# A change to a kernel

A Trainium2 kernel in Tile. Each change is traced through the code before it is run; then its result is given, and at the end why.

## The inputs

From the reference program:

~~~python
D_MODEL = 1024
BATCH = 1
SEQ = 256
DEPTH = 2
GRID_W = 64
CTX_LEN = 256
N_MIXERS = 2
RET_HEADS = 4
RET_QK_DIM = D_MODEL // RET_HEADS
RET_V_DIM = 2 * D_MODEL // RET_HEADS
RET_CHUNK = 128
NAT_HEAD_DIM = 32
NAT_HEADS = D_MODEL // NAT_HEAD_DIM
NAT_WIN_ROWS = 8
NAT_WIN_COLS = 16
MLP_HIDDEN = 4 * D_MODEL
ROPE_BASE = 10000.0
LN_EPS = 1e-5
DN_ALPHA = (2.0 * DEPTH) ** 0.25
DN_BETA = (8.0 * DEPTH) ** -0.25
N_RET_LAYERS = (DEPTH + 1) // 2
N_NAT_LAYERS = DEPTH // 2
kernel_name = 'hybrid_retention_natten_dit'
_drawn_inputs = setup_inputs
def setup_inputs(seed: int = 0) -> dict:
    key = jax.random.key(seed)
    ks = jax.random.split(key, 17)
    f32 = jnp.float32
    def nrm(k, shape, scale):
        return jax.random.normal(k, shape, f32) * scale
    qk_w = RET_HEADS * RET_QK_DIM
    v_w = RET_HEADS * RET_V_DIM
    base_decay = jnp.log(-jnp.log(1.0 - 2.0 ** (-5.0 - jnp.arange(RET_HEADS, dtype=f32))))
    return {
        'x': nrm(ks[0], (BATCH, SEQ, D_MODEL), 1.0),
        'c': nrm(ks[1], (BATCH, D_MODEL), 1.0),
        'ctx': nrm(ks[2], (BATCH, CTX_LEN, D_MODEL), 1.0),
        'c_ctx': nrm(ks[3], (D_MODEL,), 1.0),
        'ada_w': nrm(ks[4], (DEPTH, D_MODEL, 6 * D_MODEL), 0.5 * D_MODEL ** -0.5),
        'ada_b': nrm(ks[5], (DEPTH, 6 * D_MODEL), 0.02),
        'ret_w_in': nrm(ks[6], (N_RET_LAYERS, D_MODEL, 2 * qk_w + 2 * v_w), D_MODEL ** -0.5),
        'ret_w_o': nrm(ks[7], (N_RET_LAYERS, v_w, D_MODEL), DN_BETA * v_w ** -0.5),
        'ret_decay': base_decay + nrm(ks[8], (N_RET_LAYERS, 2, RET_HEADS), 0.1),
        'nat_w_in': nrm(ks[9], (N_NAT_LAYERS, D_MODEL, 3 * D_MODEL), D_MODEL ** -0.5),
        'nat_w_o': nrm(ks[10], (N_NAT_LAYERS, D_MODEL, D_MODEL), DN_BETA * D_MODEL ** -0.5),
        'nat_rpb': nrm(ks[11], (N_NAT_LAYERS, NAT_HEADS, 2 * NAT_WIN_ROWS - 1, 2 * NAT_WIN_COLS - 1), 0.1),
        'mlp_w1': nrm(ks[12], (DEPTH, D_MODEL, MLP_HIDDEN), D_MODEL ** -0.5),
        'mlp_w2': nrm(ks[13], (DEPTH, MLP_HIDDEN, D_MODEL), DN_BETA * MLP_HIDDEN ** -0.5),
        'ln_g': 1.0 + nrm(ks[14], (DEPTH, 2, D_MODEL), 0.02),
        'ln_b': nrm(ks[15], (DEPTH, 2, D_MODEL), 0.02),
    }
def setup_inputs(seed=0):
    import zlib
    import numpy as np
    out = dict(_drawn_inputs(seed))
    spreads = {}
    factors = {'ada_b': 3.274, 'nat_rpb': 64.0}
    for name, (base, spread) in spreads.items():
        noise = np.random.default_rng([zlib.crc32(name.encode()), seed]).standard_normal(out[name].shape)
        drawn = base * np.exp(spread * noise) if base else spread * noise
        out[name] = jnp.asarray(drawn.astype(out[name].dtype))
    for name, factor in factors.items():
        out[name] = (out[name] * factor).astype(out[name].dtype)
    return out
~~~

## The kernel

This version passes the check below. Parts that the changes do not touch are left out, as marked.

~~~python
import math
from contextlib import ExitStack
import numpy as np
import concourse.bass as bass
import concourse.tile as tile
from concourse import mybir
from concourse._compat import with_exitstack
F32 = mybir.dt.float32
F32R = mybir.dt.float32r
AF = mybir.ActivationFunctionType
ALU = mybir.AluOpType
PSUM = bass.MemoryType.PSUM
DRAM = bass.MemoryType.DRAM
P = 128
D = 1024
KC = D // P
NT = 512
NLAT = 256
GRID_W = 64
# ... lines 20 to 49 left out
    row = np.arange(NLAT // GRID_W).astype(f)
    col = np.arange(GRID_W).astype(f)
    inv2 = inv[p % 64]
    for nm, ax in (("row", row), ("col", col)):
# ... lines 54 to 63 left out
        self.tc, self.engine, self.on = tc, engine, on
# ... lines 65 to 94 left out
):
    nc = tc.nc
    pe, act, dve, pool, sp = (
        InOrder(tc, getattr(nc, e), e in PIN)
        for e in ("tensor", "scalar", "vector", "gpsimd", "sync")
    )
    ec = ctx.enter_context
    WB = 5
    cpool = ec(tc.tile_pool(name="cpool", bufs=1))
    rawp = ec(tc.tile_pool(name="rawp", bufs=4))
    hip = ec(tc.tile_pool(name="hip", bufs=WB))
    lop = ec(tc.tile_pool(name="lop", bufs=WB))
    smp = ec(tc.tile_pool(name="smp", bufs=4))
    scp = ec(tc.tile_pool(name="scp", bufs=8))
    arena = ec(tc.tile_pool(name="arena", bufs=1))
    dram = ec(tc.tile_pool(name="dram", bufs=1, space=DRAM))
    psp = ec(tc.tile_pool(name="psp", bufs=8, space=PSUM))
    uid = [0]
    def nm(s):
        uid[0] += 1
        return f"{s}_{uid[0]}"
    def bank(s="ps"):
        return psp.tile([P, 512], F32, tag="ps", name=nm(s))
    def slot(i, shape, dt, s):
        return arena.tile(shape, dt, tag=f"s{i}", name=nm(s))
    def scr(s, dt=F32):
        return scp.tile([P, 512], dt, tag="scr", name=nm(s))
    def tsl(t):
        return slice(t * P, (t + 1) * P)
    def split(raw_ap, hi_ap, lo_ap, eng=None):
        act.copy(out=hi_ap, in_=raw_ap)
        (eng or dve).tensor_sub(out=lo_ap, in0=raw_ap, in1=hi_ap.bitcast(F32))
    def mm3(o, a, b, start, stop):
        (ah, al), (bh, bl) = a, b
        pe.matmul(o, lhsT=ah, rhs=bh, start=start, stop=False)
        pe.matmul(o, lhsT=ah, rhs=bl, start=False, stop=False)
        pe.matmul(o, lhsT=al, rhs=bh, start=False, stop=stop)
# ... lines 132 to 185 left out
    def take(n, ahead=WB):
        first = taken[0]
        while len(units) < min(first + max(n, ahead), len(specs)):
            src, k, ncol = specs[len(units)]
            raw = rawp.tile([P, k, ncol], F32, tag="raw", name=nm("raw"))
            sp.dma_start(out=raw[:], in_=src.rearrange("(k p) n -> p k n", p=P))
            hi = hip.tile([P, k, ncol], F32R, tag="hi", name=nm("hi"))
            lo = lop.tile([P, k, ncol], F32R, tag="lo", name=nm("lo"))
            split(raw[:], hi[:], lo[:])
            units.append((hi, lo))
        taken[0] = first + n
        return units[first : first + n]
    cst = cpool.tile([P, CONSTS.shape[1]], F32, tag="cst", name="cst")
    crow = cpool.tile([96, P], F32, tag="crow", name="crow")
    sp.dma_start(out=crow[0:8, :], in_=c.rearrange("a (k p) -> (a k) p", p=P))
    act.dma_start(out=crow[8:16, :], in_=c_ctx.rearrange("(k p) -> k p", p=P))
    sp.dma_start(out=cst[:], in_=consts)
    act.dma_start(out=crow[16:48, :], in_=ln_g.rearrange("l i (k p) -> (l i k) p", p=P))
    act.dma_start(out=crow[48:80, :], in_=ln_b.rearrange("l i (k p) -> (l i k) p", p=P))
    def cv(name, p0=0, p1=P):
        o, w = CONST_COLS[name]
        return cst[p0:p1, o : o + w]
    ident = cv("ident")
    lnT = cpool.tile([P, 2, 2, 2, KC], F32, tag="lnT", name="lnT")
    cT = cpool.tile([P, KC, 16, 2], F32, tag="cT", name="cT")
    scol = cpool.tile([P, 2, KC], F32, tag="scol", name="scol")
# ... lines 212 to 225 left out
    RR = [cpool.tile([P, 2, D], F32, tag=f"R{t}", name=f"R{t}") for t in range(2)]
    R = [RR[t // 2][:, t % 2, :] for t in range(4)]
# ... lines 228 to 230 left out
    onecol = cpool.tile([P, 33], F32, tag="onecol", name="onecol")
    pool.memset(onecol[:], 0.0)
    pool.memset(onecol[:, 1:2], 1.0)
    mods = {}
    grow = {}
    for l in range(2):
        for w in range(2):
            mods[l, w] = cpool.tile([P, 2, KC, 2], F32, tag=f"mod{l}{w}", name=f"mod{l}{w}")
            grow[l, w] = dram.tile([2, D], F32, tag=f"grow{l}{w}", name=f"grow{l}{w}")
    def ada_load(l, k, offs):
        raw = rawp.tile([P, 2, 512], F32, tag="raw", name=nm("rawa"))
        w_ap = ada_w[l]
        sp.dma_start(
            out=raw[:],
            in_=bass.AP(
                w_ap.tensor,
                w_ap.offset + k * P * 6 * D + offs[0],
                [[6 * D, P], [offs[1] - offs[0], 2], [1, 512]],
            ),
        )
        return raw
    def ada_quarter_load(i, ss):
        raws = []
        for kh in range(2):
            raw = slot(ss[kh], [P, 2, 4, 256], F32, "rawq")
            for s in range(2):
                w_ap = ada_w[0][512 * kh : 512 * kh + 512, s * D + 256 * i : s * D + 256 * i + 256]
                sp.dma_start(out=raw[:, s], in_=w_ap.rearrange("(k p) n -> p k n", p=P))
            raws.append(raw)
        return raws
    def ada_bias(l, offs, nb):
        brow = smp.tile([P, 256], F32, tag="brow", name=nm("brow"), bufs=1)
        ab = ada_b[l]
        for i in range(2):
            sp.dma_start(
                out=brow[64 * i : 64 * i + 64, :nb],
                in_=bass.AP(ab.tensor, ab.offset + offs[i], [[nb, 2], [0, 32], [1, nb]]),
            )
        return brow
    def ada_mm(pr, k, nb, rhs):
        lhsT = cT[:, k, :, :].rearrange("p a t -> p (a t)")
        for j in range(4):
            pe.matmul(
                pr[32 * j : 32 * j + 32, 0:nb],
                lhsT=lhsT,
                rhs=rhs(j),
                start=(k == 0),
# ... lines 278 to 287 stand in the diff
                lhsT=row[:, i * P : (i + 1) * P],
                rhs=cv("sel"),
                start=True,
                stop=True,
            )
        m = mods[l, w]
        for s in range(2):
# ... lines 295 to 300 stand in the diff
            [(0, 0, 2), (0, 1, 0), (0, 1, 1), (0, 1, 2)]
            + [(1, 0, 0), (1, 0, 1), (1, 0, 2), (1, 1, 0), (1, 1, 1), (1, 1, 2)]
# ... lines 303 to 363 stand in the diff
                bg_done[0] += 1
                next(bgs, None)
# ... lines 366 to 376 stand in the diff
    def hs(k, a, b):
        return hTh[:, k, a:b], hTl[:, k, a:b]
    def mod_pt(src, half):
        pt = bank("pt")
        for i in range(4):
            pe.transpose(pt[:, tsl(i)], src[:, tsl(4 * half + i)], ident)
        return pt
    def mod_aff(pt, half, t, A, B):
        tmp = scr("aff")
        for i in range(4):
            k = 4 * half + i
            a, b = A[:, k, t // 2 : t // 2 + 1], B[:, k, t // 2 : t // 2 + 1]
            if half == 0:
                dve.tensor_scalar(
                    out=tmp[:, tsl(i)], in0=pt[:, tsl(i)], scalar1=a, scalar2=b, op0=ALU.mult, op1=ALU.add
                )
            else:
                act.activation(out=tmp[:, tsl(i)], in_=pt[:, tsl(i)], func=AF.Identity, scale=a, bias=b)
        return tmp
    def mod_split(tmp, half, t, eng):
        ks = slice(4 * half, 4 * half + 4)
        split(tmp[:].rearrange("p (k t) -> p k t", k=4), hTh[:, ks, tsl(t)], hTl[:, ks, tsl(t)], eng)
    def modulate(src, t, A, B):
        pts = [mod_pt(src, half) for half in range(2)]
        for half in range(2):
            tmp = mod_aff(pts[half], half, t, A, B)
# ... lines 403 to 412 left out
    def ln_tiles(gb, l, i, scaled=True):
        for a in range(2):
            if scaled:
                r = ((a * 2 + l) * 2 + i) * KC
                src = lns[r : r + KC, :].rearrange("(o k) p -> o (k p)", o=1)
            else:
                src = (ln_g, ln_b)[a][l, i : i + 1, :]
# ... lines 420 to 434 left out
    def shift_of(mv, r):
        nmr = smp.tile([P, 1], F32, tag="nmr", name=nm("nmr"))
        dve.tensor_scalar(
            out=nmr[:], in0=mv[:, 0:1], scalar1=r[:], scalar2=-1.0, op0=ALU.mult, op1=ALU.mult
        )
        return nmr
# ... lines 441 to 443 left out
    def center(t, half, mv, r, xn, shift=None):
        sl = slice(half * 512, (half + 1) * 512)
# ... lines 446 to 452 left out
    def residual(t, xn, gb):
        pool.on = True
        pool.tensor_mul(out=R[t], in0=xn, in1=gb[:, 0, :])
        pool.tensor_add(out=R[t], in0=R[t], in1=gb[:, 1, :])
        pool.on = False
    def gated(ps, t, half, G):
        tmp = scr("acc")
        dve.tensor_mul(out=tmp[:], in0=ps[:], in1=G[:, t // 2, half * 512 : (half + 1) * 512])
        return tmp
    def add_to(t, half, tmp, eng):
        sl = slice(half * 512, (half + 1) * 512)
        eng.tensor_add(out=R[t][:, sl], in0=R[t][:, sl], in1=tmp[:])
    def accumulate(ps, t, half, G, fast=False):
        add_to(t, half, gated(ps, t, half, G), dve if fast else pool)
    S_TH, S_TL, S_VH, S_VL, S_GS, S_SH, S_SL, S_T0, S_T1 = range(9)
    pq = [bank("pq") for _ in range(2)]
    pv = [bank("pv") for _ in range(4)]
    AQ = ((S_GS, S_SH), (S_SL, S_VH))
    def quarter_loads(i):
        raws = ada_quarter_load(i, AQ[i % 2])
        for a, src in enumerate((x, ctx_in)):
            cols = slice(256 * i, 256 * i + 256)
            sp.dma_start(out=RR[a][:, :, cols], in_=src[0][:, cols].rearrange("(t p) c -> p t c", p=P))
        return raws
# ... lines 477 to 485 stand in the diff
            out=lgn[:, 0], in_=ret_decay[0].rearrange("(o d) h -> o (d h)", o=1).broadcast_to([P, 8])
        )
        act.activation(out=lgn[:, 0], in_=lgn[:, 0], func=AF.Exp)
        pool.tensor_scalar_mul(out=lgn[:, 0], in0=lgn[:, 0], scalar1=-1.0)
        pool.tensor_scalar_mul(out=lgn[:, 1], in0=lgn[:, 0], scalar1=256.0)
        lgm = cpool.tile([P, 4], F32, tag="lgm", name="lgm")
        pool.tensor_scalar_mul(out=lgm[:], in0=lgn[:, 0, 4:8], scalar1=-1.0)
        dt = slot(S_VL, [P, 5, 384], F32, "dt")
        sp.dma_start(out=dt[:, 0], in_=dist)
        pool.tensor_scalar_max(out=dt[:, 1], in0=dt[:, 0], scalar1=0.0)
        for i, op in ((2, ALU.min), (3, ALU.is_ge), (4, ALU.is_le)):
            pool.tensor_scalar(
                out=dt[:, i], in0=dt[:, 0], scalar1=0.0, scalar2=-1.0 if i == 2 else 1.0 / 16.0,
                op0=op, op1=ALU.mult,
            )
        return lgn, lgm, dt
    def make_strip(h, lgn, lgm, dt):
        e = [scr("e")[:, :384] for _ in range(4)]
        lf, lb = lgn[:, 0, h : h + 1], lgn[:, 0, 4 + h : 5 + h]
        act.activation(out=e[0], in_=dt[:, 1], func=AF.Exp, scale=lf)
        act.activation(out=e[1], in_=dt[:, 2], func=AF.Exp, scale=lb)
        act.activation(out=e[2], in_=dt[:, 0], func=AF.Exp, scale=lf, bias=lgn[:, 1, h : h + 1])
        act.activation(
            out=e[3], in_=dt[:, 0], func=AF.Exp, scale=lgm[:, h : h + 1], bias=lgn[:, 1, 4 + h : 5 + h]
# ... lines 510 to 514 left out
        dve.tensor_scalar_mul(out=strip(h)[:, 0], in0=e[2], scalar1=1.0 / 16.0)
    raws = quarter_loads(0)
    brows = slot(S_T1, [P, 4, P], F32, "brows")
    for j in range(4):
        act.dma_start(
            out=brows[32 * j : 32 * j + 32],
            in_=bass.AP(
                ada_b.tensor,
                ada_b.offset + (j // 2) * D + (j % 2) * P,
# ... lines 524 to 570 stand in the diff
    cosr = cv("cosrow").unsqueeze(2).broadcast_to([P, 4, 64])
    cosc = cv("coscol").unsqueeze(1).broadcast_to([P, 4, 64])
    def sin_ap(dc, p0, p1):
        if dc == 0:
            return cv("sinrow", p0, p1).unsqueeze(2).broadcast_to([64, 4, 64])
        return cv("sincol", p0, p1).unsqueeze(1).broadcast_to([64, 4, 64])
    def rotate(pb, th, tl):
        for dc in range(2):
            ps = pb[dc]
            lat = ps[:, :NLAT].rearrange("p (r c) -> p r c", r=4)
            t12 = scr("t12")
            t1 = t12[:, :NLAT].rearrange("p (r c) -> p r c", r=4)
            t2 = t12[:, NLAT:].rearrange("p (r c) -> p r c", r=4)
            act.copy(out=th[:, dc, NLAT:], in_=ps[:, NLAT:])
            dve.tensor_mul(out=t1, in0=lat, in1=cosr if dc == 0 else cosc)
            dve.tensor_mul(out=t2[0:64], in0=lat[64:128], in1=sin_ap(dc, 64, 128))
            dve.tensor_mul(out=t2[64:128], in0=lat[0:64], in1=sin_ap(dc, 0, 64))
# ... lines 588 to 594 stand in the diff
            for dc in range(2):
# ... lines 596 to 602 stand in the diff
            act.copy(out=vh[:, t, :], in_=pv[t][:])
            dve.tensor_sub(out=vl[:, t, :], in0=pv[t][:], in1=vh[:, t, :].bitcast(F32))
    G1 = None
    for h in range(RH):
        last = h == RH - 1
        if h == 0:
            qkh = slot(S_TH, [P, 4, NT], F32R, "qkh")
            qkl = slot(S_TL, [P, 4, NT], F32R, "qkl")
            vh = slot(S_VH, [P, 4, DV], F32R, "vh")
# ... lines 612 to 618 stand in the diff
            proj_T(qkh[:, 0:2], qkl[:, 0:2])
            proj_T(qkh[:, 2:4], qkl[:, 2:4])
            vh = slot(S_VH, [P, 4, DV], F32R, "vh")
            vl = slot(S_VL, [P, 4, DV], F32R, "vl")
            pv = [bank("pv") for _ in range(4)]
            for u in range(4):
                ((wh, wl),) = take(1)
                for t in range(4):
# ... lines 627 to 646 stand in the diff
            res = []
            o = 0
            for sc in range(4):
                w = NT if sc >= 2 else NLAT
                pS = bank("pS")
                for dc in range(2):
                    mm3(
                        pS[:, :w],
                        (kh[:, dc, tsl(sc)], kl[:, dc, tsl(sc)]),
                        (qh[:, dc, 0:w], ql[:, dc, 0:w]),
                        dc == 0,
                        dc == 1,
                    )
                off = P - (sc % 2) * P
                tmp = scr("sm")
                if sc >= 2:
                    dve.tensor_mul(
                        out=tmp[:].rearrange("p (a t) -> p a t", a=2),
# ... lines 665 to 673 left out
        if h == 0:
            pg = gate(0)
# ... lines 676 to 678 left out
            pg = gate(1)
            act.activation(out=gs[:, 1, :], in_=pg[:], func=AF.Silu)
        else:
            S = masked_scores()
            for t in range(2):
                pg = gate(t)
# ... lines 685 to 687 left out
        for t in range(4):
            po = bank("po")
            scs = list(range(4)) if t < 2 else [2, 3]
            for i, sc in enumerate(scs):
                a, b = S[sc]
                mm3(po[:], (a[:, tsl(t)], b[:, tsl(t)]), (vh[:, sc, :], vl[:, sc, :]), i == 0, i == len(scs) - 1)
            bs = smp.tile([P, 6], F32, tag="st", name=nm("bs"))
            dve.bn_stats(out=bs[:], in_=po[:])
            mv = smp.tile([P, 2], F32, tag="mv", name=nm("mv"))
            dve.bn_aggr(out=mv[:], in_=bs[:])
            r = rstd_of(mv)
            on = scr("on")[:] if t < 2 else gs[:, t, :]
            dve.tensor_scalar(
                out=on, in0=po[:], scalar1=mv[:, 0:1], scalar2=r[:], op0=ALU.subtract, op1=ALU.mult
            )
            if t < 2:
                pool.tensor_mul(out=gs[:, t, :], in0=on, in1=gs[:, t, :])
        oh = slot(S_TH, [P, 4, NT], F32R, "oh")
        ol = slot(S_TL, [P, 4, NT], F32R, "ol")
        def to_oT(t):
            pT = bank("pT")
            for i in range(4):
                pe.transpose(pT[:, tsl(i)], gs[:, t, tsl(i)], ident)
# ... lines 711 to 726 stand in the diff
                wh, wl = us[k // 2]
                mm3(pw[:], (oh[:, k, tsl(t)], ol[:, k, tsl(t)]), (wh[:, k % 2, :], wl[:, k % 2, :]), k == 0, k == 3)
            return pw
        def tok(t, half, us):
            accumulate(tok_mm(t, half, us), t, half, G1)
        if not last:
            for half in range(2):
                us = take(2)
                for t in range(4):
                    tok(t, half, us)
                    if half == 0 and t < 2:
                        to_oT(t + 2)
# ... lines 739 to 745 stand in the diff
            ln_tiles(gb, 0, 0)
            A, B = fold(0, 0, 0, 1)
            xns = []
            for i in range(2):
                xn2 = slot((S_VH, S_GS)[i], [P, 2, D], F32, "xn")
                xns += [xn2[:, 0, :], xn2[:, 1, :]]
            def proj(t, half):
                return gated(tok_mm(t, half, wus[half]), t, half, G1)
            def white(t, mv, r):
                act.activation(out=xns[t], in_=R[t], func=AF.Identity, scale=r[:], bias=shift_of(mv, r)[:])
# ... lines 756 to 760 left out
            for e in ORDER:
                e.on = True
            add_to(0, 0, proj(0, 0), pool)
            to_oT(2)
            add_to(0, 1, proj(0, 1), dve)
# ... lines 766 to 768 left out
            m0 = moments(0)
            add_to(1, 0, proj(1, 0), pool)
            white(0, *m0)
            tmp = proj(1, 1)
            p0 = turn(0)
# ... lines 774 to 782 left out
            tmp = proj(2, 1)
            p1 = turn(1)
# ... lines 785 to 806 left out
    HS = [S_T0, S_T1, S_SH, S_SL, S_TH, S_TL, S_GS, S_VH]
    LAT, ALL, CTX = slice(0, NLAT), slice(0, NT), slice(NLAT, NT)
    def mm1(us, sl, pb, ks=range(KC)):
        for i in range(2):
            for k in ks:
                wh, wl = us[k // 4]
# ... lines 813 to 816 left out
    G2 = None
    rpb_flat = nat_rpb.rearrange("a h r c -> a (h r c)")
    for hf in range(2):
# ... lines 820 to 825 left out
        if hf == 0:
# ... lines 827 to 832 left out
            mm1(us, LAT, pbs[0], range(4, KC))
# ... lines 834 to 836 left out
            us += take(2, 2)
            mm1(us[2:4], LAT, pbs[1], range(0, 4))
            p3 = turn(3)
            mm1(us[2:4], LAT, pbs[1], range(4, KC))
            f3 = affine(3, p3)
            take(0, 1)
            for half in range(2):
                mod_split(f3[half], half, 3, dve)
            for fp in range(2):
                evac1(pbs[fp], LAT, hts[fp])
            for e in ORDER:
                e.on = False
            for t in range(4):
                residual(t, xns[t], gb)
            for fp in range(2):
# ... lines 852 to 858 stand in the diff
            us = take(2)
            mm1(us, ALL, pb)
            dve.on = hf == 0
            evac1(pb, ALL, ht)
            dve.on = False
            hid.append(ht)
            if hf:
                bg(2)
            if hf == 0 and fp < 6:
                ps_ = slice(16 * (fp - 2), 16 * (fp - 1))
                sp.dma_start(out=rpb_copies[ps_, :], in_=rpb_flat.broadcast_to([16, NRPB]))
        if G2 is None:
            G2 = load_gate(0, 1)
        for half in range(2):
            last = hf == 1 and half == 1
            pb = [bank("p2") for _ in range(4)]
            def mm2(t, u, un):
                wh, wl = un
                for kk in range(2):
                    k = 2 * u + kk
                    ht = hid[u]
                    mm3(
                        pb[t][:], (ht[:, kk, 0, tsl(t)], ht[:, kk, 1, tsl(t)]), (wh[:, kk, :], wl[:, kk, :]),
                        k == 0, k == 15,
                    )
            nheld = 4 if last else 0
            for u in range(8 - nheld):
                (un,) = take(1)
                for t in range(4):
                    mm2(t, u, un)
                bg()
            if not last:
# ... lines 891 to 897 stand in the diff
            ln_tiles(gb, 0, 1)
            A, B = fold(0, 1, 1, 0)
            xns = []
            for t in range(4):
                if t % 2 == 0:
                    xn2 = slot(HS[t // 2], [P, 2, D], F32, "xn")
                xns.append(xn2[:, t % 2, :])
                for i in range(4):
# ... lines 906 to 914 stand in the diff
    wm = cv("wmask").unsqueeze(1).broadcast_to([P, 12, 64])
    qds = [dram.tile([4, 2, HD, NLAT], F32, tag=f"qd{g}", name=f"qd{g}") for g in range(8)]
    kds = [dram.tile([4, 2, HD, NT], F32, tag=f"kd{g}", name=f"kd{g}") for g in range(8)]
    N_Q, N_K0, N_K1, N_V, N_B, N_P0, N_P1 = S_GS, S_SH, S_SL, S_TH, S_TL, S_VH, S_T1
    N_OH, N_OL = S_T0, S_VL
    q3 = {}
    k3 = {}
    nq = [0]
    nus = {}
    def project(kind, g):
        w, ds = (NLAT, qds) if kind == "q" else (NT, kds)
        if g % 2 == 0:
            nus[kind] = take(2)
        us = nus[kind]
        i = g % 2
        pb = bank("pn")
        for k in range(KC):
            wh, wl = us[k // 4]
            mm3(pb[:, :w], (wh[:, k % 4, tsl(i)], wl[:, k % 4, tsl(i)]), hs(k, 0, w), k == 0, k == KC - 1)
        hi, lo = scr("nhi", F32R), scr("nlo", F32R)
# ... lines 935 to 937 left out
        else:
            tmp = scr("qs")
            dve.tensor_scalar_mul(out=tmp[:, :w], in0=pb[:, :w], scalar1=QS)
            split(tmp[:, :w], hi[:, :w], lo[:, :w])
        for a, src in enumerate((hi, lo)):
# ... lines 943 to 961 left out
    def project_v(half, t):
        if t == 0:
            vu[0] = take(4)
        ps = bank("pnv")
        for k in range(KC):
            wh, wl = vu[0][k // 2]
            mm3(ps[:], hs(k, t * P, (t + 1) * P), (wh[:, k % 2, :], wl[:, k % 2, :]), k == 0, k == KC - 1)
        act.copy(out=vtile(t, half), in_=ps[:])
    def load_bias(hp):
# ... lines 971 to 974 left out
        for r in range(2):
            for i in range(2):
                src = bass.AP(
# ... lines 978 to 993 left out
    def scores(g, jp):
        if jp == 0:
            sums[g] = (
                smp.tile([P, 2, 4], F32, tag="mn", name=nm("mn"), bufs=2),
                smp.tile([P, 2, 4], F32, tag="sums", name=nm("sums"), bufs=2),
# ... lines 999 to 1001 left out
        for j, qt, ps in todo:
            pe.matmul(ps[:], lhsT=q3[g][:, j, tsl(qt)], rhs=k3[g][:, j, :], start=True, stop=True)
        for j, qt, ps in todo:
            s = scr("s")
            dve.tensor_tensor_reduce(
# ... lines 1007 to 1009 left out
                scale=1.0,
# ... lines 1011 to 1073 left out
    G1 = load_gate(1, 0, 1)
# ... lines 1075 to 1092 left out
        wh, wl = un
        oTh, oTl = oTs[0]
        for kk in range(2):
# ... lines 1096 to 1137 left out
    xn2 = slot(N_K0, [P, 2, D], F32, "xn")
    gb = slot(N_K1, [P, 2, D], F32, "gb")
    ln_tiles(gb, 1, 0)
    A, B = fold(1, 0, 1, 1)
# ... lines 1142 to 1147 left out
        e.on = True
# ... lines 1149 to 1159 left out
    shift = shift_of(mv0, r0)
# ... lines 1161 to 1170 left out
    shift = shift_of(mv1, r1)
# ... lines 1172 to 1177 left out
        e.on = False
    for t in range(2):
        residual(t, xn2[:, t, :], gb)
    G2 = load_gate(1, 1, 1)
# ... lines 1182 to 1184 left out
    for kh in range(2):
        for f2 in range(2):
            mm1(us4[2 * f2 : 2 * f2 + 2], LAT, pbs[f2], range(4 * kh, 4 * kh + 4))
    for f4 in range(8):
        ht = slot(HS1[f4], [P, 4, 2, NLAT], F32R, "hid1")
        for f2 in range(2):
            if f4 == 0:
                pb = pbs[f2]
            else:
                us = take(2)
                pb = [bank("p1") for _ in range(2)]
# ... lines 1196 to 1202 left out
    def mm2b(t, half, u, un, only=None):
        wh, wl = un
        for i, (ps, cols) in enumerate(parts[t, half]):
# ... lines 1206 to 1223 left out
    held = take(4)
    for e in (pe, act, dve, pool):
        e.on = True
    st1 = scr("st1")[:, :24].rearrange("p (q s) -> p q s", q=4)
    def quarter(q):
        return slice(256 * q, 256 * q + 256)
    gq = {}
    def gate_quarter(q):
        ps = parts[1, q // 2][(q // 2) * (q % 2)][0][:, quarter(q % 2)]
        gq[q] = scr("acc")
        dve.tensor_mul(out=gq[q][:, :256], in0=ps, in1=G2[:, 0, quarter(q)])
    def add_quarter(q):
        dve.tensor_add(out=R[1][:, quarter(q)], in0=R[1][:, quarter(q)], in1=gq[q][:, :256])
    def stat_quarter(q):
        dve.bn_stats(out=st1[:, q, :], in_=R[1][:, quarter(q)])
    def store(t, sl):
        sp.dma_start(out=out[0, tsl(t), sl], in_=xn2[:, t, sl])
    def last_norm(t, a, sl, mv, r):
        xn = xn2[:, t, sl]
        dve.scalar_tensor_tensor(
            out=xn,
            in0=xn if a else R[t][:, sl],
            scalar=r[:] if a else mv[:, 0:1],
            in1=gb[:, a, sl],
            op0=ALU.mult if a else ALU.subtract,
            op1=ALU.add if a else ALU.mult,
        )
        if a:
            store(t, sl)
    def gain_offset(t, sl):
        xn = xn2[:, t, sl]
        pool.tensor_mul(out=xn, in0=xn, in1=gb[:, 0, sl])
        pool.tensor_add(out=xn, in0=xn, in1=gb[:, 1, sl])
        store(t, sl)
    for half in range(2):
        for u in range(14, 16):
            mm2b(0, half, u, held[2 * (u - 14) + half])
# ... lines 1261 to 1280 stand in the diff
    m1 = moments(1)
    last_norm(0, 1, quarter(0), *m0)
    gain_offset(0, quarter(1))
    for a in range(2):
        for half in range(2):
            last_norm(1, a, slice(512 * half, 512 * half + 512), *m1)
_INS = [
    "x", "c", "ctx", "c_ctx", "ada_w", "ada_b", "ret_w_in", "ret_w_o", "ret_decay",
    "nat_w_in", "nat_w_o", "nat_rpb", "mlp_w1", "mlp_w2", "ln_g", "ln_b",
]
_OUTS = [((1, 256, 1024), "float32")]
def kernel(**inputs):
# ... lines 1293 to 1301 left out
    for name, a in named:
        arrays[f"in_{name}_dram"] = a
        args.append(nc.dram_tensor(f"in_{name}_dram", a.shape, _mybir.dt.from_np(a.dtype), kind="ExternalInput").ap())
    for i, (shape, dtype) in enumerate(_OUTS):
        dt = _mybir.dt.from_np(_np.dtype(dtype))
        args.append(nc.dram_tensor(f"out_{i}_dram", shape, dt, kind="ExternalOutput").ap())
# ... lines 1308 to 1311 left out
~~~

## The check

Each version is built for the chip and then run in the instruction-level simulator with its race detector on. The run must end, and the outputs must be finite and agree with the reference within bounds. A version can fail by a data race, a semaphore race, a deadlock, NaN or inf, wrong values, a read of memory that it has not written, or a refusal by the build. The simulator fills memory that was never written with NaN and refuses most reads of bytes that still belong to an earlier tile. Tile gives a tile its slot at its first write; tiles of one tag take their slots in the order in which the code first writes them, while other ready work may be reordered; a deadlock over slots is found when the kernel is built. The race detector takes semaphore waits and drains, with what follows from them, as order. Queue order serves between TensorE's matmuls and transposes, except in the row-tile case below; on another engine it does not order a compute instruction's write after an earlier compute instruction's read, whatever the distance. It also counts as data races, when nothing orders them, two engines on one PSUM bank and 32-partition quadrant, reads included; two matmuls from different row tiles of one tiling mode into one bank and quadrant; and two Pool instructions in which different Q7 cores both read or both write the same 16 partitions, the cores being counted from each operand's start partition. A wait on an engine's compute instruction covers its earlier compute instructions. Most reads of SBUF or PSUM bytes last written under another tensor's name are refused, padding included.

## Change 1, to the kernel above

~~~diff
--- before.py
+++ after.py
@@ -278,10 +278,13 @@
                 stop=(k == KC - 1),
                 tile_position=(0, 32 * j),
             )
-    def ada_columns(l, w, pr, brow, nb, c0):
+    def ada_row(pr, brow, nb, p0=0, p1=P, row=None):
+        if row is None:
+            row = smp.tile([P, 256], F32, tag="row", name=nm("row"), bufs=1)
+        dve.tensor_add(out=row[p0:p1, :nb], in0=pr[p0:p1, 0:nb], in1=brow[p0:p1, :nb])
+        return row
+    def ada_columns(l, w, pr, row, nb, c0):
         ni = nb // P
-        row = smp.tile([P, 256], F32, tag="row", name=nm("row"), bufs=1)
-        dve.tensor_add(out=row[:, :nb], in0=pr[:, 0:nb], in1=brow[:, :nb])
         for i in range(ni):
             pe.matmul(
                 pr[:, 256 + 8 * i : 264 + 8 * i],
@@ -295,6 +298,32 @@
             src = pr[:, 256 : 256 + 8 * ni].rearrange("p (i s j t) -> p s j i t", i=ni, s=2, j=2)[:, s]
             dst = m[:, s, c0 : c0 + 2 * ni, :].rearrange("p (j i) t -> p j i t", i=ni)
             dve.tensor_scalar_add(out=dst, in0=src, scalar1=float(s))
+    def on_pe(l, w, part):
+        return (l, w, part) in ((0, 0, 2), (1, 1, 2))
+    def bg_load(l, w, part, offs, n):
+        if l == 1 or w == 0:
+            return ada_load(l, n, offs)
+        raw = rawp.tile([P, 2, 512], F32, tag="raw", name=nm("rawa"))
+        w_ap = ada_w[l][256 * (n % 4) : 256 * (n % 4) + 256, offs[n // 4] : offs[n // 4] + 512]
+        sp.dma_start(out=raw[:], in_=w_ap.rearrange("(k p) n -> p k n", p=P))
+        return raw
+    def weigh(acc, raw, t, k, first):
+        col = scol[:, t, k : k + 1]
+        if first:
+            dve.tensor_scalar_mul(out=acc, in0=raw, scalar1=col)
+        else:
+            dve.scalar_tensor_tensor(out=acc, in0=raw, scalar=col, in1=acc, op0=ALU.mult, op1=ALU.add)
+    def fold_rows(pr, js, nt, src):
+        for t in range(nt):
+            for i, j in enumerate(js):
+                pe.matmul(
+                    pr[32 * j : 32 * j + 32, 0:256],
+                    lhsT=onecol[:, 1 - t : 33 - t],
+                    rhs=src(t)[:, i * 256 : (i + 1) * 256],
+                    start=(t == 0),
+                    stop=(t == nt - 1),
+                    tile_position=(0, 32 * j),
+                )
     def bg_stream():
         plan = []
         for l, w, part in (
@@ -303,61 +332,57 @@
         ):
             sh, sc, g = 3 * w * D, (3 * w + 1) * D, (3 * w + 2) * D
             offs = (sh + 512 * part, sc + 512 * part) if part < 2 else (g, g + 512)
-            for k in range(KC):
-                plan.append((l, w, part, offs, k))
-        nxt = ada_load(plan[0][0], plan[0][4], plan[0][3])
+            for n in range(KC):
+                plan.append((l, w, part, offs, n))
+        nxt = bg_load(*plan[0])
         yield
-        for n, (l, w, part, offs, k) in enumerate(plan):
+        for step, (l, w, part, offs, n) in enumerate(plan):
             raw = nxt
-            if n + 1 < len(plan):
-                nl, _, _, noffs, nk = plan[n + 1]
-                nxt = ada_load(nl, nk, noffs)
-            if l == 1 and (w, part) != (1, 2):
-                if k == 0:
+            if step + 1 < len(plan):
+                nxt = bg_load(*plan[step + 1])
+            nt = 2 if l == 0 or (w == 0 and part < 2) else 1
+            if n == 0:
+                brow = ada_bias(l, offs, 256)
+                row = None
+            if on_pe(l, w, part):
+                if n == 0:
+                    pr = bank("pada")
+                ada_mm(pr, n, 256, lambda j: raw[:, j // 2, (j % 2) * 256 : (j % 2 + 1) * 256])
+                if n == KC - 1:
+                    row = ada_row(pr, brow, 256)
+            elif l == 0:
+                for kk in range(2):
+                    for t in range(nt):
+                        weigh(spare(t), raw[:, kk, :], t, 2 * (n % 4) + kk, n % 4 == 0 and kk == 0)
+                if n % 4 == 3:
+                    yield
+                    s = n // 4
+                    pr = bank("pada")
+                    fold_rows(pr, (2 * s, 2 * s + 1), nt, spare)
+                    row = ada_row(pr, brow, 256, 64 * s, 64 * s + 64, row)
+            else:
+                if n == 0:
                     acc = slot(S_VL, [P, 2, D], F32, "acc")
-                flat = raw[:].rearrange("p a n -> p (a n)")
-                for t in range(2):
-                    if k == 0:
-                        dve.on = (l, w, part) == (1, 0, 0)
-                        dve.tensor_scalar_mul(out=acc[:, t], in0=flat, scalar1=scol[:, t, k : k + 1])
-                        dve.on = False
-                    else:
-                        dve.scalar_tensor_tensor(
-                            out=acc[:, t], in0=flat, scalar=scol[:, t, k : k + 1], in1=acc[:, t],
-                            op0=ALU.mult, op1=ALU.add,
-                        )
-                if k == KC - 1:
-                    brow = ada_bias(l, offs, 256)
+                for t in range(nt):
+                    dve.on = n == 0 and (w, part) == (0, 0)
+                    weigh(acc[:, t], raw[:].rearrange("p a n -> p (a n)"), t, n, n == 0)
+                    dve.on = False
+                if n == KC - 1:
                     pr = bank("pada")
-                    for t in range(2):
-                        for j in range(4):
-                            pe.matmul(
-                                pr[32 * j : 32 * j + 32, 0:256],
-                                lhsT=onecol[:, 1 - t : 33 - t],
-                                rhs=acc[:, t, j * 256 : (j + 1) * 256],
-                                start=(t == 0),
-                                stop=(t == 1),
-                                tile_position=(0, 32 * j),
-                            )
-            else:
-                if k == 0:
-                    brow = ada_bias(l, offs, 256)
-                    pr = bank("pada")
-                ada_mm(pr, k, 256, lambda j: raw[:, j // 2, (j % 2) * 256 : (j % 2 + 1) * 256])
-            if k == KC - 1:
+                    fold_rows(pr, range(4), nt, lambda t: acc[:, t])
+                    row = ada_row(pr, brow, 256)
+            if n == KC - 1:
                 if part < 2:
-                    ada_columns(l, w, pr, brow, 256, 4 * part)
+                    ada_columns(l, w, pr, row, 256, 4 * part)
                 else:
-                    row = smp.tile([P, 256], F32, tag="row", name=nm("row"), bufs=1)
-                    dve.tensor_add(out=row[:], in0=pr[:, 0:256], in1=brow[:])
                     for t in range(2 - l):
-                        sp.dma_start(
+                        (sp if on_pe(l, w, part) and l else pool).dma_start(
                             out=grow[l, w][t].rearrange("(j c) -> j c", j=4), in_=row[t:P:32, :]
                         )
             yield
     bgs = bg_stream()
     bg_done = [0]
-    bg_max = [33]
+    bg_max = [39]
     def bg(n=1):
         for _ in range(n):
             if bg_done[0] < bg_max[0]:
@@ -366,11 +391,11 @@
     def bg_until(n):
         while bg_done[0] < n:
             bg()
-    def load_gate(l, w, nt=2):
+    def load_gate(l, w, nt=2, eng=nc.scalar):
         G = cpool.tile([P, 2, D], F32, tag="G", name=nm("G"))
         gt = grow[l, w]
         for t in range(nt):
-            act.dma_start(out=G[:, t, :], in_=gt[t : t + 1, :].broadcast_to([P, D]))
+            eng.dma_start(out=G[:, t, :], in_=gt[t : t + 1, :].broadcast_to([P, D]))
         return G
     hTh = cpool.tile([P, KC, NT], F32R, tag="hTh", name="hTh")
     hTl = cpool.tile([P, KC, NT], F32R, tag="hTl", name="hTl")
@@ -477,9 +502,11 @@
     def quarter_ada(pr, raws, kh):
         for k in range(4 * kh, 4 * kh + 4):
             ada_mm(pr, k, P, lambda j: raws[kh][:, j // 2, k - 4 * kh, (j % 2) * P : (j % 2 + 1) * P])
-    strips = [slot(S_T0 + i, [P, 2, 2, 384], F32, "strips") for i in range(2)]
+    strips = [slot(S_T0 + i, [P, 2048], F32, "strips") for i in range(2)]
     def strip(h):
-        return strips[h // 2][:, h % 2]
+        return strips[h // 2][:, (h % 2) * 768 : (h % 2 + 1) * 768].rearrange("p (a u) -> p a u", a=2)
+    def spare(t):
+        return strips[t][:, 1536:2048]
     def strip_tables():
         lgn = cpool.tile([P, 2, 8], F32, tag="lgn", name="lgn")
         sp.dma_start(
@@ -524,47 +551,67 @@
                 [[0, 32], [256, 4], [1, P]],
             ),
         )
-    pr = bank("pada")
-    for kh in range(2):
-        quarter_ada(pr, raws, kh)
+    def quarter_rows(i, raws):
+        pr = bank("pada")
+        for kh in range(2):
+            quarter_ada(pr, raws, kh)
+        return pr, ada_row(pr, brows[:, i], P)
+    def quarter_weights(i):
+        return take(1, 2)[0], take(1, 1 if i < 3 else WB)[0]
+    def chunk(k):
+        pt = bank("pt")
+        for t in range(4):
+            pe.transpose(pt[:, tsl(t)], R[t][:, tsl(k)], ident)
+        return pt
+    def modulate_chunk(k, pt):
+        m = mods[0, 0]
+        tmp = scr("aff")
+        dve.tensor_scalar(
+            out=tmp[:, :NLAT], in0=pt[:, :NLAT], scalar1=m[:, 1, k, 0:1], scalar2=m[:, 0, k, 0:1],
+            op0=ALU.mult, op1=ALU.add,
+        )
+        act.activation(
+            out=tmp[:, NLAT:], in_=pt[:, NLAT:], func=AF.Identity, scale=m[:, 1, k, 1:2], bias=m[:, 0, k, 1:2]
+        )
+        split(tmp[:], hTh[:, k, :], hTl[:, k, :])
+    def quarter_q(k, kk, wq):
+        wh, wl = wq
+        for dc in range(2):
+            mm3(pq[dc][:], (wh[:, kk, tsl(dc)], wl[:, kk, tsl(dc)]), hs(k, 0, NT), k == 0, k == KC - 1)
+    def quarter_v(k, kk, wv):
+        wh, wl = wv
+        for t in range(4):
+            mm3(pv[t][:], hs(k, t * P, (t + 1) * P), (wh[:, kk, :], wl[:, kk, :]), k == 0, k == KC - 1)
+    pr, row = quarter_rows(0, raws)
+    ada_columns(0, 0, pr, row, P, 0)
+    wq, wv = quarter_weights(0)
+    raws = quarter_loads(1)
+    tabs = strip_tables()
+    for k in range(2):
+        modulate_chunk(k, chunk(k))
     for i in range(4):
-        ada_columns(0, 0, pr, brows[:, i], P, 2 * i)
-        wq = take(1, 2)[0]
-        wv = take(1, 1 if i < 3 else WB)[0]
+        k = 2 * i
+        quarter_q(k, 0, wq)
         if i < 3:
-            raws = quarter_loads(i + 1)
-        if i == 0:
-            tabs = strip_tables()
-        m = mods[0, 0]
-        for k in (2 * i, 2 * i + 1):
-            pt = bank("pt")
-            for t in range(4):
-                pe.transpose(pt[:, tsl(t)], R[t][:, tsl(k)], ident)
-            tmp = scr("aff")
-            dve.tensor_scalar(
-                out=tmp[:, :NLAT], in0=pt[:, :NLAT], scalar1=m[:, 1, k, 0:1], scalar2=m[:, 0, k, 0:1],
-                op0=ALU.mult, op1=ALU.add,
-            )
-            act.activation(
-                out=tmp[:, NLAT:], in_=pt[:, NLAT:], func=AF.Identity, scale=m[:, 1, k, 1:2], bias=m[:, 0, k, 1:2]
-            )
-            split(tmp[:], hTh[:, k, :], hTl[:, k, :])
-        for kk in range(2):
-            k = 2 * i + kk
-            wh, wl = wq
-            for dc in range(2):
-                mm3(pq[dc][:], (wh[:, kk, tsl(dc)], wl[:, kk, tsl(dc)]), hs(k, 0, NT), k == 0, k == KC - 1)
-            wh, wl = wv
-            for t in range(4):
-                mm3(pv[t][:], hs(k, t * P, (t + 1) * P), (wh[:, kk, :], wl[:, kk, :]), k == 0, k == KC - 1)
+            pr, row = quarter_rows(i + 1, raws)
+        quarter_v(k, 0, wv)
+        if i < 3:
+            pt = chunk(k + 2)
+            ada_columns(0, 0, pr, row, P, k + 2)
+            modulate_chunk(k + 2, pt)
+            wnext = quarter_weights(i + 1)
+            if i < 2:
+                raws = quarter_loads(i + 2)
+        quarter_q(k + 1, 1, wq)
+        if i < 3:
+            modulate_chunk(k + 3, chunk(k + 3))
+        quarter_v(k + 1, 1, wv)
+        if i < 3:
+            wq, wv = wnext
         act.on = dve.on = True
         for h in ((), (0,), (1,), (2, 3))[i]:
             make_strip(h, *tabs)
         act.on = dve.on = False
-        if i < 3:
-            pr = bank("pada")
-            for kh in range(2):
-                quarter_ada(pr, raws, kh)
     for a in range(2):
         dve.tensor_scalar_mul(out=RR[a][:], in0=RR[a][:], scalar1=ALPHA)
     pe.on = sp.on = False
@@ -588,7 +635,7 @@
             dve.tensor_sub(out=tl[:, dc, NLAT:], in0=ps[:, NLAT:], in1=th[:, dc, NLAT:].bitcast(F32))
             dve.tensor_add(out=t12[:, :NLAT], in0=t12[:, :NLAT], in1=t12[:, NLAT:])
             split(t12[:, :NLAT], th[:, dc, :NLAT], tl[:, dc, :NLAT])
-    def proj_T(th, tl):
+    def proj_T(th, tl, first=False):
         pb = [bank("pq") for _ in range(2)]
         for u in range(2):
             ((wh, wl),) = take(1)
@@ -596,7 +643,8 @@
                 for kk in range(4):
                     k = 4 * u + kk
                     mm3(pb[dc][:], (wh[:, kk, tsl(dc)], wl[:, kk, tsl(dc)]), hs(k, 0, NT), k == 0, k == KC - 1)
-            bg()
+            if first:
+                bg()
         rotate(pb, th, tl)
     def evac_v(pv, vh, vl):
         for t in range(4):
@@ -612,7 +660,7 @@
             vl = slot(S_VL, [P, 4, DV], F32R, "vl")
             rotate(pq, qkh[:, 0:2], qkl[:, 0:2])
             evac_v(pv, vh, vl)
-            proj_T(qkh[:, 2:4], qkl[:, 2:4])
+            proj_T(qkh[:, 2:4], qkl[:, 2:4], True)
         else:
             qkh = slot(S_TH, [P, 4, NT], F32R, "qkh")
             qkl = slot(S_TL, [P, 4, NT], F32R, "qkl")
@@ -627,20 +675,25 @@
                     for kk in range(2):
                         k = 2 * u + kk
                         mm3(pv[t][:], hs(k, t * P, (t + 1) * P), (wh[:, kk, :], wl[:, kk, :]), k == 0, k == KC - 1)
-                if u % 2:
+                if u:
                     bg()
             evac_v(pv, vh, vl)
         qh, ql, kh, kl = qkh[:, 0:2], qkl[:, 0:2], qkh[:, 2:4], qkl[:, 2:4]
         gs = slot(S_GS, [P, 4, DV], F32, "gs")
         gu = take(4)
-        def gate(t):
-            pg = bank("pg")
+        def gates(ts, between=()):
+            pgs = [bank("pg") for _ in ts]
             for k in range(KC):
                 wh, wl = gu[k // 2]
-                mm3(pg[:], hs(k, t * P, (t + 1) * P), (wh[:, k % 2, :], wl[:, k % 2, :]), k == 0, k == KC - 1)
-                if h == 0 and k == 3:
+                for t, pg in zip(ts, pgs):
+                    mm3(pg[:], hs(k, t * P, (t + 1) * P), (wh[:, k % 2, :], wl[:, k % 2, :]), k == 0, k == KC - 1)
+                if h == 0 and k % 4 == 3 and (k < 4 or len(ts) > 1):
                     bg()
-            return pg
+                if k in between:
+                    between[k]()
+            return pgs
+        def gate(t):
+            return gates((t,))[0]
         def masked_scores():
             hi = slot(S_SH, [P, 3 * 512], F32R, "sh")
             lo = slot(S_SL, [P, 3 * 512], F32R, "sl")
@@ -711,16 +764,15 @@
             pv_ = pT[:].rearrange("p (k t) -> p k t", k=4)
             act.copy(out=oh[:, :, tsl(t)], in_=pv_)
             dve.tensor_sub(out=ol[:, :, tsl(t)], in0=pv_, in1=oh[:, :, tsl(t)].bitcast(F32))
-        for t in (2, 3):
-            pg = gate(t)
+        between = {4: lambda: to_oT(0), 5: lambda: to_oT(1)}
+        for t, pg in zip((2, 3), gates((2, 3), between)):
             sg = scr("sg")
             act.activation(out=sg[:], in_=pg[:], func=AF.Silu)
             pool.tensor_mul(out=gs[:, t, :], in0=sg[:], in1=gs[:, t, :])
-            to_oT(t - 2)
             bg()
         if G1 is None:
             bg_until(9)
-            G1 = load_gate(0, 0)
+            G1 = load_gate(0, 0, eng=nc.gpsimd)
         def tok_mm(t, half, us):
             pw = bank("pw")
             for k in range(4):
@@ -739,7 +791,7 @@
                     elif t % 2 == 1:
                         bg()
         else:
-            bg_until(33)
+            bg_until(39)
             wus = take(4)
             wus = (wus[:2], wus[2:])
             gb = slot(S_VL, [P, 2, D], F32, "gb")
@@ -852,7 +904,7 @@
                 mm1(us[2 * fp : 2 * fp + 2], CTX, pbs[fp])
                 evac1(pbs[fp], CTX, hts[fp])
             hid += hts
-        bg_max[0] = 73
+        bg_max[0] = 79
         for fp in range(len(hid), 8):
             ht = hslot(fp)
             pb = [bank("p1") for _ in range(2)]
@@ -891,7 +943,7 @@
                 for t in range(4):
                     accumulate(pb[t], t, half, G2)
                 continue
-            bg_until(73)
+            bg_until(79)
             bg_max[0] = 200
             held = take(4)
             gb = slot(S_VL, [P, 2, D], F32, "gb")
@@ -906,9 +958,12 @@
                     mm2(t, 4 + i, held[i])
                     if i == 1 and t >= 2:
                         modulate(xns[t - 2], t - 2, A, B)
+                dve.on = True
+                tmp = gated(pb[t], t, 1, G2)
                 stat(t, 0)
-                accumulate(pb[t], t, 1, G2, fast=True)
+                add_to(t, 1, tmp, dve)
                 stat(t, 1)
+                dve.on = False
                 normalize(t, xns[t])
     QS = -float(HD) ** -0.5
     ZO = 2 * 384
@@ -1261,20 +1316,21 @@
         add_to(0, half, gated(parts[0, half][0][0], 0, half, G2), dve)
         stat(0, half)
     m0 = moments(0)
-    last_norm(0, 0, quarter(0), *m0)
-    shift = shift_of(*m0)
-    for sl in (slice(512, D), quarter(1)):
-        act.activation(out=xn2[:, 0, sl], in_=R[0][:, sl], func=AF.Identity, scale=m0[1][:], bias=shift[:])
-    gain_offset(0, slice(512, D))
     for u in range(14, 16):
         mm2b(1, 0, u, held[2 * (u - 14)])
     for i in range(2):
         for u in range(14, 16):
             mm2b(1, 1, u, held[2 * (u - 14) + 1], i)
+    last_norm(0, 0, quarter(0), *m0)
+    for q in range(2):
+        gate_quarter(q)
+    shift = shift_of(*m0)
+    for sl in (slice(512, D), quarter(1)):
+        act.activation(out=xn2[:, 0, sl], in_=R[0][:, sl], func=AF.Identity, scale=m0[1][:], bias=shift[:])
+    gain_offset(0, slice(512, D))
     for f, q in (
-        (gate_quarter, 0), (gate_quarter, 1), (add_quarter, 0), (add_quarter, 1), (stat_quarter, 0),
-        (stat_quarter, 1), (gate_quarter, 2), (add_quarter, 2), (gate_quarter, 3), (stat_quarter, 2),
-        (add_quarter, 3), (stat_quarter, 3),
+        (add_quarter, 0), (add_quarter, 1), (stat_quarter, 0), (stat_quarter, 1), (gate_quarter, 2),
+        (add_quarter, 2), (gate_quarter, 3), (stat_quarter, 2), (add_quarter, 3), (stat_quarter, 3),
     ):
         f(q)
     stats[1] = st1
~~~

### Trace

1. The hunks, in order.
- `ada_row` split out of `ada_columns`: smp tag "row", bufs=1, with a partition range.
- `on_pe`, `bg_load`, `weigh`, `fold_rows` added.
- `bg_stream` rewritten: layer 0, w=1 goes through DVE sums in `spare(t)`; `nt` is 1 for some layer 1 parts; an extra yield; gate rows stored from pool or sp.
- `bg_max` 33 to 39; `load_gate` takes a raw engine.
- `strips` become [P,2048] on S_T0 and S_T1, with `spare` at 1536:2048.
- Quarter loop rotated: `pq`, `pv`, "pada", "pt" banks; hi/lo/raw units.
- `proj_T` flag, `gates` with `between`, G1 through gpsimd, counts 39 and 79.
- Layer 0 last half: `gated` before `stat`, DVE pinned.
- Tail: matmuls and `gate_quarter` moved up.

2. Do the counts still mark the same work? There are ten parts of 8 steps plus one first yield. Steps 2 to 9 are (0,0,2), so `bg_until(9)` still ends with its row stored. (0,1,0), (0,1,1), (0,1,2) take 8+2 yields each: 9+30=39. Five layer 1 parts add 40: 79. The last part ends at 87; `bg_max` is 200. The bg calls in the natten section are left out; eight were needed after 73 and eight are needed after 79. The counts agree with the printed constants.

3. Does the new layer 0 sum give the old rows? For n=0, `bg_load` takes rows 0:256, columns `offs[0]`:+512, as [P,2,512]; kk=0 has first=True and writes `spare(t)` before any read. n=3, kk=1 uses k=7. After the yield, s=0 and js=(0,1): quadrant j gets `spare[:, i*256:(i+1)*256]`. The old slice was `raw[:, j//2, (j % 2) * 256 ...]`, the same columns. n=4 restarts `spare` only after `fold_rows` has read it in the code, an overlap Tile tracks. n=7: s=1, js=(2,3), columns from `offs[1]`. Values agree.

4. Is half of `row` or `pr` read unwritten? At s=0 only partitions 0:64 of `pr` are written, and `ada_row` reads 0:64. At s=1 a new bank holds 64:128 and `ada_row(..., 64, 128, row)` fills the rest of the same row. `ada_columns` reads all of `row` only then. It writes columns 256:272 of that second bank on all partitions and reads just those. Its `start=True` clears bits of quadrants whose sums are already complete and consumed through `row`; the Trainium skill's PSUM page says only bits, not data, are cleared. The matmuls use row position 0 throughout, so no two row tiles meet in a bank. `row` and `brow` have one buffer, and each successor is first written after the part's last reader. Closed.

5. With nt=1, are t=1 values used? Layer 1 has nt=2 for w=0, part 0 and 1, which modulate all 512 tokens. (1,0,2), (1,1,0), (1,1,1) have nt=1: `onecol[:, 1:33]` puts the sum in row 32j and zero elsewhere, with start and stop both true at t=0. Row 32j+1 is bias, finite. The users are `load_gate(1, 0, 1)`, `fold(1, 0, 1, 1)` and LAT columns only. No context value is needed.

6. Does `spare` hit other data in S_T0 or S_T1? Heads take 0:768 and 768:1536 of each strip; 1536:2048 is separate. The tile is 8192 B, the size of `[P, 4, 2, NLAT]` tiles; the HS slots also carry 8192 B `xn2`. `brows` shares S_T1: its last read is `quarter_rows(3)` at i=2, and `strips[1]` is first written by `make_strip(2)` at i=3. The next S_T0 user is a hidden tile after `bg_until(39)`, when all layer 0 sums are finished. `acc` in S_VL starts only after `bg_max[0] = 79`, behind the `residual` reads of `gb`.

7. Quarter loop banks. Before it: pada, pt, pt, all freed. i=0: `quarter_q` 2 banks, pada 3, `pv` 7, `chunk(2)` 8; `ada_columns` and `modulate_chunk` free two; `chunk(3)` 7. i=1 and i=2: 6 held, pada 7, pt 8. i=3: 6. Eight exist, and freeing pr and pt needs no later bank.

8. Quarter loop data. i=0 reads `hs(0)`, `hs(1)`, modulated before the loop. `chunk(2)` needs quarter 1, loaded before the loop; loads(2) at i=0 serves i=1, loads(3) at i=1 serves i=2. loads(2) reuses S_GS, S_SH after raws 0 were read; loads(3) reuses S_SL, S_VH after `quarter_rows(1)`. `ada_columns(..., k + 2)` writes m columns k+2, k+3 before both modulations. Good.

9. Weight slots, the sharpest place. At i=2, `quarter_weights(3)` makes units 6,7, then with WB=5 units up to 11. Units 4,5 still have reads ahead (`quarter_q(5)`, `quarter_v(5)`). Live hi tiles are 4 to 8, five slots; units 9, 10, 11 must wait. Can this close a cycle? Unit 9 waits for `quarter_q(5)`, which needs `hs(5)`, modulated at i=1. Unit 10 waits for `quarter_v(5)`, behind `chunk(7)` in the code. That needs R and a bank; its bank needs older modulations only. Unit 11 waits for `quarter_q(7)`, needing `modulate_chunk(7)`, on ACT and DVE, outside the `act.on = dve.on = True` span, so it may go ahead of blocked splits. Raws 8 to 11 take four slots freed by splits 4 to 7, and no sync load follows that PE needs here. In the old loop unit 11 waited in the same way behind unit 6 ahead of the modulations. No cycle appears; the InOrder body is left out.

10. Heads. `gates((2, 3), between)` holds 2 pg, one pT, plus pada: under 8. `k in ()` is false for the default. `to_oT(0)` at k=4 reads `gs[:, 0]`, finished by the po loop, and `oh` follows the last scores. In later heads pv 4 plus one pada fits.

11. Gate stores. `row[t:P:32]` to `grow` from pool and G1 from gpsimd are plain copies, SBUF to DRAM and back, with the dependency through the DRAM tile. The skill's DMA page says queue order would not serve; Tile waits on the store's semaphore.

12. Layer 0 last half: `gated` reads `pb[t]` and G2 only, `stat(t, 0)` reads half 0, `add_to` changes half 1, and `stat(t, 1)` follows. Values unchanged. Tail: `gate_quarter(0)`, `(1)` read `parts[1, 0]`, complete after u=15; `mm2b` moves ahead as a block. Each gq is made before its `add_quarter`, and the pinned order follows the code, so no data dependency runs against it.

13. Forecast: no fault found. The riskiest new access is the hi/lo writes of units 9 to 11 at i=2; unpinned splits and `hs(5)` already made at i=1 close it. Left-out InOrder and natten bg lines keep some doubt.

Verdict before the run: it passes the check (chance of passing: 80 in 100).

### Result

The version passed the check.

## Why change 1 passed

A near version deadlocked:

~~~text
DeadlockException: Deadlock detected!
Tile brow_761_4768 (needed by I-4769, InstDMACopy from kernel.py::68) is waiting for a slot of tag 'brow' of pool 'smp' (bufs=1); all of that tag's slots are held by brow_457_2809.
Tile hid_624_3739 (needed by I-3909, InstTensorCopy from kernel.py::68) is waiting for a slot of tag 's7' of pool 'arena' (bufs=1); all of that tag's slots are held by strips_9_125.
Tile hi_673_4141 (needed by I-4143, InstTensorCopy from kernel.py::68) is waiting for a slot of tag 'hi' of pool 'hip' (bufs=5); all of that tag's slots are held by hi_570_3485, hi_610_3688, hi_627_3767, hi_635_3824, hi_665_4073.
[cut]
~~~

From that version to this one (the hunks that bear on the fault; 5 others are left out):

~~~diff
--- before.py
+++ after.py
@@ -383,5 +383,5 @@
     bgs = bg_stream()
     bg_done = [0]
-    bg_max = [33]
+    bg_max = [39]
     def bg(n=1):
         for _ in range(n):
@@ -768,5 +792,5 @@
                         bg()
         else:
-            bg_until(33)
+            bg_until(39)
             wus = take(4)
             wus = (wus[:2], wus[2:])
@@ -881,5 +905,5 @@
                 evac1(pbs[fp], CTX, hts[fp])
             hid += hts
-        bg_max[0] = 73
+        bg_max[0] = 79
         for fp in range(len(hid), 8):
             ht = hslot(fp)
@@ -920,5 +944,5 @@
                     accumulate(pb[t], t, half, G2)
                 continue
-            bg_until(73)
+            bg_until(79)
             bg_max[0] = 200
             held = take(4)
~~~

The place most easily broken is the lifetime of the strips, which now also hold `spare(t)`. Each of the three parts (0,1,0), (0,1,1), (0,1,2) yields 8+2 times, so layer 0 ends at 9+30=39. `bg_until(39)` before the tail of the last head finishes every `fold_rows(pr, ..., spare)` before a hidden tile first writes S_T0. The old 33 matched 9+3*8.

The near version already has the longer stream but stops at 33, after four of the ten yields of (0,1,2). The message says a `hid` tile waits for tag s7, which is S_T0, held by `strips_9_125`. With 33, the last reads of that tile come in later `bg()` calls, behind the hidden tile in the code. The message also shows `brow_457_2809` holding the only brow slot and all five hi slots held. Likely the remaining `raw` loads and matmuls stand behind those weights, which closes the cycle; the message is cut, so the exact chain is not shown.

The deciding rule is from the code and the slot rule: a tile keeps its slot until its last accessor, so its readers must not depend on its successor. The moves to 39 and 79 are the lines that differ here. Whether they alone clear the deadlock, without the 5 hunks left out, is not run.

The trace in hindsight. Steps 2 and 6 decided it: the recount 9+30=39, and "The next S_T0 user is a hidden tile after `bg_until(39)`". Step 13 ranked the hi/lo units 9 to 11 as riskiest; the near message points to the s7 slot, which step 6 had closed. Recounted: 10 parts, 1+80+6=87 yields, 79 after five layer 1 parts, 8192 B per `strips` tile, peak 8 banks, live units 4 to 8. Steps 2, 6 and 9 leaned on left-out lines (natten calls of `bg`, code between the heads and the hidden tiles, the `InOrder` body). The pass settles for the build and simulator that these hide no deadlock; it settles nothing about the chip.

To carry over. When a background generator gains yields and keeps state in a borrowed arena slot, recount every `bg_until` and `bg_max` constant against the yields, and check that the slot's last read comes before its next tile's first write.
